# A change to a kernel

A Trainium2 kernel in raw Bass. Each change is traced through the code before it is run; then its result is given, and at the end why.

## The inputs

From the reference program:

~~~python
D_MODEL = 1024
BATCH = 1
SEQ = 2048
DEPTH = 1
DEC_BATCH = 8
DEC_SEQ = 8
PAST_LEN = 4096
PAGE_SIZE = 128
HEAD_DIM = 64
H_A = 4
H_B = 6
H_C = 6
D_A = H_A * HEAD_DIM
D_B = H_B * HEAD_DIM
D_C = H_C * HEAD_DIM
D_MIX = D_A + D_B + D_C
D_FF = 4 * D_MODEL
DILATIONS = ((128, 1), (512, 4), (2048, 16))
MAX_WINDOW = 2048
BLK = 128
MLSTM_CHUNK = 128
RMS_EPS = 1e-6
SB_BIAS_INIT = -8.0
PROJ_SIZES = (D_A, D_A, D_A, D_A, H_A, H_A, D_B, D_B, D_B, D_C, D_C, D_C)
PROJ_COLS = sum(PROJ_SIZES)
kernel_name = 'hymba_mlstm_dilated_stickbreaking_step'
_drawn_inputs = setup_inputs
def setup_inputs(seed: int = 0) -> dict:
    key = jax.random.key(seed)
    ks = jax.random.split(key, 24)
    nrm = jax.random.normal
    n_pages = PAST_LEN // PAGE_SIZE
    n_phys = (DEC_BATCH * n_pages * 5) // 4
    wb = min(MAX_WINDOW, PAST_LEN)
    page_table = jax.random.permutation(ks[9], n_phys)[:DEC_BATCH * n_pages]
    page_table = page_table.reshape(DEC_BATCH, n_pages).astype(jnp.int32)
    return {
        'x_prompt': nrm(ks[0], (BATCH, SEQ, D_MODEL), jnp.float32),
        'x_sample': nrm(ks[1], (DEC_BATCH, DEC_SEQ, D_MODEL), jnp.float32),
        'state_mlstm_c': 0.1 * nrm(ks[2], (DEPTH, DEC_BATCH, H_A, HEAD_DIM, HEAD_DIM), jnp.float32),
        'state_mlstm_n': 0.5 * nrm(ks[3], (DEPTH, DEC_BATCH, H_A, HEAD_DIM), jnp.float32),
        'state_mlstm_m': 0.5 * nrm(ks[4], (DEPTH, DEC_BATCH, H_A), jnp.float32),
        'cache_win_k': nrm(ks[5], (DEPTH, DEC_BATCH, wb, H_B, HEAD_DIM), jnp.float32),
        'cache_win_v': nrm(ks[6], (DEPTH, DEC_BATCH, wb, H_B, HEAD_DIM), jnp.float32),
        'cache_sb_k': nrm(ks[7], (DEPTH, n_phys, PAGE_SIZE, H_C, HEAD_DIM), jnp.float32),
        'cache_sb_v': nrm(ks[8], (DEPTH, n_phys, PAGE_SIZE, H_C, HEAD_DIM), jnp.float32),
        'page_table': page_table,
        'w_in': nrm(ks[10], (DEPTH, D_MODEL, PROJ_COLS), jnp.float32) * D_MODEL ** -0.5,
        'b_igate': 0.1 * nrm(ks[11], (DEPTH, H_A), jnp.float32),
        'b_fgate': 3.0 + 0.1 * nrm(ks[12], (DEPTH, H_A), jnp.float32),
        'b_sb': SB_BIAS_INIT + 0.1 * nrm(ks[21], (DEPTH, H_C), jnp.float32),
        'g_mlstm': 1.0 + 0.05 * nrm(ks[13], (DEPTH, D_A), jnp.float32),
        'w_out': nrm(ks[14], (DEPTH, D_MIX, D_MODEL), jnp.float32) * D_MIX ** -0.5,
        'g_pre_mix': 1.0 + 0.05 * nrm(ks[15], (DEPTH, D_MODEL), jnp.float32),
        'g_post_mix': 1.0 + 0.05 * nrm(ks[16], (DEPTH, D_MODEL), jnp.float32),
        'g_pre_mlp': 1.0 + 0.05 * nrm(ks[17], (DEPTH, D_MODEL), jnp.float32),
        'g_post_mlp': 1.0 + 0.05 * nrm(ks[18], (DEPTH, D_MODEL), jnp.float32),
        'w_up': nrm(ks[19], (DEPTH, D_MODEL, D_FF), jnp.float32) * D_MODEL ** -0.5,
        'w_down': nrm(ks[20], (DEPTH, D_FF, D_MODEL), jnp.float32) * D_FF ** -0.5,
    }
def setup_inputs(seed=0):
    import zlib
    import numpy as np
    out = dict(_drawn_inputs(seed))
    spreads = {}
    factors = {'b_sb': 8.0}
    for name, (base, spread) in spreads.items():
        noise = np.random.default_rng([zlib.crc32(name.encode()), seed]).standard_normal(out[name].shape)
        drawn = base * np.exp(spread * noise) if base else spread * noise
        out[name] = __import__('jax').numpy.asarray(drawn.astype(out[name].dtype))
    for name, factor in factors.items():
        out[name] = (out[name] * factor).astype(out[name].dtype)
    return out
~~~

## The kernel

This version passes the check below. Parts that the changes do not touch are left out, as marked.

~~~python
from contextlib import ExitStack
import concourse.bass as bass
from concourse import mybir
F32 = mybir.dt.float32
F32R = mybir.dt.float32r
I32 = mybir.dt.int32
ALU = mybir.AluOpType
ACT = mybir.ActivationFunctionType
AX = mybir.AxisListType
P = 128
D = 1024
KD = D // P
HD = 64
HA, HB, HC = 4, 6, 6
NA, NB, NC = HA * HD, HB * HD, HC * HD
SEQ = 2048
NT = SEQ // P
DB, DT = 8, 8
NS = DB * DT
# ... lines 20 to 23 left out
PAGES, PAGE = 32, 128
# ... lines 25 to 36 left out
GA, GC, GB = 0, 4, 10
GROUPS = 16
class Mem:
    def __init__(self, nc, ctx, phase, kept=False):
# ... lines 41 to 46 left out
    def sb(self, name, shape, dt=F32):
        return self.ctx.enter_context(self.nc.sbuf_tensor(f"{self.phase}_{name}", shape, dt))
    def at(self, name, shape, place, dt=F32):
        n = 4
        for x in shape[1:]:
            n *= x
        tile = self.nc.alloc_sbuf_tensor_at(f"{self.phase}_{name}", shape, dt, offset=place[0])
        place[0] += -(-n // 32) * 32
        assert place[0] <= place[1]
        return tile
    def ps(self, name, shape):
        return self.ctx.enter_context(self.nc.psum_tensor(f"{self.phase}_{name}", shape, F32))
    def sem(self, name):
        self.sems.append(self.nc.alloc_semaphore(f"{self.phase}_{name}"))
        return self.sems[-1]
# ... lines 62 to 72 left out
def project_phase(nc, A, S, O, F):
    TILES = NT + 1
    WIDE = 3 * NC
    with ExitStack() as ctx:
# ... lines 77 to 85 left out
        ident = m.sb("ident", [P, P])
        X = [m.sb(f"X{i}", [P, D]) for i in range(2)]
        early = [nc.sbuf_base - 8 * D, nc.sbuf_base]
# ... lines 89 to 96 left out
        ms = m.sb("ms", [P, TILES])
# ... lines 98 to 102 left out
        E1, NCH, RX = HD + 1, NT, 3
# ... lines 104 to 181 left out
        y_out = [m.sem(f"y_out{i}") for i in range(2)]
# ... lines 183 to 189 left out
        consts = m.sem("consts")
# ... lines 191 to 309 left out
        def _(sp):
# ... lines 311 to 394 left out
            def result(c):
                sp.wait_ge(yc_ok, c + 1)
                sp.dma_start(S["yT"][0:2, :, c * P:(c + 1) * P].rearrange("g p t -> p g t"), YT[c % 2][:, :, :]).then_inc(y_out[c % 2], 16)
# ... lines 398 to 403 left out
            for v in range(3 * TILES):
# ... lines 405 to 427 left out
                if p == 2 and t == 4:
                    sp.dma_start(O["p_m"][0:1, :], mr[0:1, NCH, :]).then_inc(o_out, 16)
                if p == 2 and t in (5, 7, 9, 11):
                    F.load(sp, S, (t - 5) // 2)
# ... lines 432 to 444 stand in the diff
            for s in range(2):
# ... lines 446 to 541 left out
        def _(dve):
# ... lines 543 to 553 left out
            def low(t):
                dve.wait_ge(hi_ok, t + 1)
                for h in range(2):
                    if t == NT:
                        x = HH[t % 3][:, 4 * h:4 * h + 4, NS:P]
                        ins = dve.tensor_tensor(x, HP[:, h, :].rearrange("p (k t) -> p k t", k=4)[:, :, NS:P], x.bitcast(F32), ALU.subtract)
                        continue
                    ins = dve.tensor_tensor(HL[t % 3][:, 4 * h:4 * h + 4, :], HP[:, h, :].rearrange("p (k t) -> p k t", k=4),
                                            HH[t % 3][:, 4 * h:4 * h + 4, :].bitcast(F32), ALU.subtract)
                ins.then_inc(lo_ok, 1)
                if t == 0:
                    for k in range(2, KD):
                        first_low(k)
                dve.wait_ge(ms_ok, t + 1)
                dve.reciprocal(rs[:, t:t + 1], ms[:, t:t + 1]).then_inc(rs_ok, 1)
# ... lines 569 to 668 left out
            def turned_out(c):
                dve.wait_ge(yt_ok, c + 1)
                if c >= 2:
                    dve.wait_ge(y_out[c % 2], 16 * (c // 2))
                for g in range(2):
                    ins = dve.tensor_copy(YT[c % 2][:, g, :], pY[g][:, 0, :])
                ins.then_inc(yc_ok, 1)
# ... lines 676 to 717 left out
            for t in range(TILES):
# ... lines 719 to 732 left out
                    state(t)
# ... lines 734 to 742 stand in the diff
            def turn_tile(t):
# ... lines 744 to 874 left out
class FirstPair:
    CH = 512
# ... lines 877 to 879 left out
        self.first = self.last - 8 * SEQ - 32
        place = [self.first, self.last]
        self.Q, self.K, self.bsb = m.at("Q", [P, SEQ], place), m.at("K", [P, SEQ], place), m.at("bsb", [P, HC], place)
        self.first_in = [m.sem(f"first_in{i}") for i in range(4)]
# ... lines 884 to 888 left out
def stick_prompt_phase(nc, A, S, O, F):
    CH, QT_ = 512, 4
# ... lines 891 to 893 left out
    LEAD, TURN, NZ, NR, NW, NT_ = 2, 5, 4, 6, 3, 4
# ... lines 895 to 913 left out
        Q = [F.Q, m.sb("Q1", [P, SEQ])]
        K = [F.K, m.sb("K1", [P, SEQ])]
        V = [m.sb(f"V{i}", [P, SEQ // P, P]) for i in range(2)]
        PR = [m.sb(f"PR{i}", [P, QT_, 2, CH + 1]) for i in range(2)]
        W = [m.sb(f"W{i}", [P, QT_, 2, CH]) for i in range(NW)]
        T = [m.sb(f"T{i}", [P, CH]) for i in range(NT_)]
        m.sb("apart", [P, (F.last - nc.sbuf_base + 3) // 4])
        G = [m.sb(f"G{i}", [P, CH]) for i in range(NR)]
        R = [m.sb(f"R{i}", [P, CH + 1]) for i in range(NR)]
        YS = [m.sb(f"YS{i}", [P, CH]) for i in range(2)]
        ident = m.sb("ident", [P, P])
# ... lines 925 to 928 left out
        ZP = [m.ps(f"ZP{i}", [P, CH]) for i in range(NZ)]
# ... lines 930 to 932 left out
        consts = m.sem("consts")
        b_in, first_in = F.b_in, F.first_in
# ... lines 935 to 947 left out
        y_ok = m.sem("y_ok")
        y_out = [m.sem(f"y_out{i}") for i in range(2)]
# ... lines 950 to 1126 left out
def dilated_prompt_phase(nc, A, S, O, T):
# ... lines 1128 to 1176 left out
    with ExitStack() as ctx:
        m = Mem(nc, ctx, "pb")
        Q = [m.sb(f"Q{i}", [P, SEQ]) for i in range(3)]
        K = [m.sb(f"K{i}", [P, SEQ]) for i in range(3)]
# ... lines 1181 to 1190 left out
        FN = m.sb("FN", [P, SEQ])
        RD = m.sb("RD", [P, SEQ])
        mask = m.sb("mask", [P, 2 * P])
        assert nc.sbuf_base <= T.first
        AC = [m.ps(f"AC{i}", [P, 512]) for i in range(4)]
        ST = m.ps("ST", [P, 2, 512])
        SA = m.ps("SA", [P, 2, 512])
        consts = m.sem("consts")
        ones_ok = m.sem("ones_ok")
        qk_in = [m.sem(f"qk_in{i}") for i in range(3)]
        v_in = [m.sem(f"v_in{i}") for i in range(2)]
        m_out = [m.sem(f"m_out{i}") for i in range(2)]
        r_in = [m.sem(f"r_in{i}") for i in range(2)]
# ... lines 1204 to 1206 left out
        first_in = [m.sem(f"first_in{i}") for i in range(4)]
# ... lines 1208 to 1217 left out
        fn_ok = m.sem("fn_ok")
        ln_ok = m.sem("ln_ok")
# ... lines 1220 to 1225 stand in the diff
        def upto(h, j):
            return CY * h + j + 1
        def kept(h):
            return slice(h % 2 * HD, (h % 2 + 1) * HD)
# ... lines 1230 to 1232 left out
        def _(sp):
            def load_qk(h):
                g, d, i = h // 2, slice(h % 2 * HD, (h % 2 + 1) * HD), h % 3
                if h >= 3:
                    sp.wait_ge(st_ok, upto(h - 3, CY - 1))
                if h == 0:
# ... lines 1239 to 1245 stand in the diff
                    for a in range(2):
                        sp.dma_start(dst[a * HD:(a + 1) * HD, :], src[d, 0:SEQ]).then_inc(qk_in[i], 16)
# ... lines 1248 to 1268 left out
            def spread(h):
# ... lines 1270 to 1273 left out
                if h >= 2:
                    sp.wait_ge(sub_ok, upto(h - 2, CY - 1))
                sp.dma_start(MB[s][:, :], row_bcast(S["bm"][h, 2, :], P)).then_inc(mb_in[s], 16)
            def store(h):
                sp.wait_ge(y_ok, 4 * h + 4)
                sp.dma_start(S["yT"][NA // P + h // 2, kept(h), 0:SEQ], RD[kept(h), :]).then_inc(y_out, 16)
            load_qk(0)
            load_qk(1)
            load_v(0)
            for h in range(HB):
# ... lines 1284 to 1301 left out
        def _(pool):
# ... lines 1303 to 1313 left out
            def select(j):
# ... lines 1315 to 1317 left out
                ins = pool.affine_select(out=x[:, :, 0:P], in_=x[:, :, 0:P], compare_op=ALU.is_ge, fill=0.0, base=0,
                                         pattern=[[0, 2], [1, P]], channel_multiplier=-1)
                n = sum(width(b, u) == 2 * P for u in us)
                if n:
                    ins = pool.affine_select(out=x[:, 0:n, P:], in_=x[:, 0:n, P:], compare_op=ALU.is_ge, fill=0.0, base=0,
                                             pattern=[[0, n], [-1, P]], channel_multiplier=1)
                ins.then_inc(sel_ok, 1)
            def output(h, k, selected):
                c = slice(k * 512, (k + 1) * 512)
                pool.wait_ge(rd_ok, 4 * h + k + 1)
                pool.wait_ge(sel_ok, selected)
                pool.tensor_tensor(RD[kept(h), c], FN[kept(h), c], RD[kept(h), c], ALU.mult).then_inc(y_ok, 1)
                pool.wait_ge(y_ok, 4 * h + k + 1)
            for j in range(TOTAL):
# ... lines 1332 to 1341 stand in the diff
                x = EX[j % NE]
# ... lines 1343 to 1390 left out
        def _(dve):
# ... lines 1392 to 1450 left out
                    total(done // CY, (done % CY - 17) // 2)
# ... lines 1452 to 1457 stand in the diff
                return slice(i * HALF, (i + 1) * HALF)
            def natural(a):
                h, (b, us) = a // CY, ahead(a)
# ... lines 1461 to 1506 left out
class SampleState:
# ... lines 1508 to 1510 left out
        place = [nc.sbuf_usable_end // 32 * 32 - 19 * 1024, nc.sbuf_usable_end // 32 * 32]
        self.first = place[0]
# ... lines 1513 to 1515 left out
        self.C0 = m.at("C0", [HD + 1, DB, HA, HD], place)
# ... lines 1517 to 1520 left out
        self.ident = m.at("ident", [P, P], place)
# ... lines 1522 to 1527 left out
        self.y_out = m.sem("y_out")
# ... lines 1529 to 1542 left out
    def build(self, pool):
# ... lines 1544 to 1554 left out
        pool.affine_select(out=self.ident[:, :], in_=self.ident[:, :], compare_op=ALU.not_equal, fill=1.0, base=0,
                           pattern=[[-1, P]], channel_multiplier=1)
        pool.affine_select(out=self.bcol[:, :, :], in_=self.bcol[:, :, :], compare_op=ALU.is_ge, fill=0.0, base=0,
                           pattern=[[-DT, DB], [1, NS]], channel_multiplier=0).then_inc(self.built, 1)
        pool.wait_ge(self.built, 2)
        pool.affine_select(out=self.bcol[:, :, :], in_=self.bcol[:, :, :], compare_op=ALU.is_ge, fill=0.0, base=DT - 1,
                           pattern=[[DT, DB], [-1, NS]], channel_multiplier=0).then_inc(self.built, 1)
        pool.wait_ge(self.built, 3)
        pool.affine_select(out=self.tri[:, :], in_=self.tri[:, :], compare_op=ALU.is_ge, fill=0.0, base=0,
                           pattern=[[1, NS]], channel_multiplier=-1)
        pool.affine_select(out=self.mask[:, :], in_=self.mask[:, :], compare_op=ALU.is_ge, fill=NEG, base=0,
                           pattern=[[-1, NS]], channel_multiplier=1)
        pool.affine_select(out=self.blk[:, :], in_=self.blk[:, :], compare_op=ALU.is_ge, fill=0.0, base=0,
                           pattern=[[-DT, DB]], channel_multiplier=1)
        pool.affine_select(out=self.blast[:, :], in_=self.blast[:, :], compare_op=ALU.is_equal, fill=0.0, base=-(DT - 1),
                           pattern=[[-DT, DB]], channel_multiplier=1).then_inc(self.built, 1)
        pool.wait_ge(self.built, 4)
        pool.affine_select(out=tri, in_=tri, compare_op=ALU.is_ge, fill=0.0, base=0,
                           pattern=[[-DT, n], [0, DT]], channel_multiplier=1)
        pool.affine_select(out=mask, in_=mask, compare_op=ALU.is_ge, fill=NEG, base=DT - 1,
                           pattern=[[DT, n], [0, DT]], channel_multiplier=-1)
        pool.affine_select(out=last, in_=last, compare_op=ALU.is_equal, fill=0.0, base=-(DT - 1),
                           pattern=[[-DT, n], [0, DT]], channel_multiplier=1)
        pool.affine_select(out=self.blk[:, :], in_=self.blk[:, :], compare_op=ALU.is_ge, fill=0.0, base=DT - 1,
                           pattern=[[DT, DB]], channel_multiplier=-1).then_inc(self.built, 1)
# ... lines 1580 to 1583 left out
class CachedWindow:
    NK, TL, HW, STORES = 3, 10, 32, 16 * 5
    def __init__(self, nc, ctx):
        m = Mem(nc, ctx, "cw")
        self.K = [m.sb(f"K{i}", [P, self.TL, NB]) for i in range(self.NK)]
        self.V = [m.sb(f"V{i}", [P, self.TL, NB]) for i in range(self.NK)]
        self.k_in = [m.sem(f"k_in{i}") for i in range(self.NK)]
# ... lines 1591 to 1598 stand in the diff
        pool.memset(fold[:, :], 0.0).then_inc(self.consts, 1)
        pool.wait_ge(self.consts, 1)
        pool.affine_select(out=ident[:, :], in_=ident[:, :], compare_op=ALU.not_equal, fill=1.0, base=0,
                           pattern=[[-1, P]], channel_multiplier=1).then_inc(self.consts, 1)
        for c in range(P // HW):
            pool.wait_ge(self.consts, 2 + c)
            pool.affine_select(out=fold[:, :], in_=fold[:, :], compare_op=ALU.not_equal, fill=1.0, base=-c * HW,
                               pattern=[[-1, HW]], channel_multiplier=1).then_inc(self.consts, 1)
# ... lines 1607 to 1612 left out
def mlstm_sample_phase(nc, A, S, O, W, T):
    E1, ROUNDS = HD + 1, 4
    with ExitStack() as ctx:
        m = Mem(nc, ctx, "ms")
        m.adopt(T.mem)
        m.sb("skip", [P, DB * PAGES])
        C1 = m.sb("C1", [E1, DB, HA, HD])
        YT = m.sb("YT", [P, 2, NS])
        m1 = m.sb("m1", [NS, HA])
        eps = m.sb("eps", [NS, 1])
        gm = T.gm
        CT = m.sb("CT", [P, DB, HA, HD + 1])
        f, nf, ig, lf, bb, aa, am, gg, ng, dn, sq, rs = (
# ... lines 1626 to 1651 left out
        dec_ps, dec_ok, old_ok, new_ps, new_ok = (m.sem(x) for x in ("dec_ps", "dec_ok", "old_ok", "new_ps", "new_ok"))
# ... lines 1653 to 1658 stand in the diff
            pool.memset(CT[:, :, :, :], 0.0).then_inc(zero_ok, 1)
            for g in range(2):
                pool.tensor_tensor(QM[:, g, :, :], T.QT[:, g, None, :].broadcast_to([P, DB, NS]), T.bcol[:, :, :], ALU.mult).then_inc(qm_ok, 1)
            W.build(pool)
# ... lines 1663 to 1671 left out
        def _(sp):
            for b in range(W.NK):
                W.load(sp, b, W.K, A["cache_win_k"], W.k_in)
                W.load(sp, b, W.V, A["cache_win_v"], W.v_in)
            sp.wait_ge(T.y_out, 16 * HB)
            sp.wait_ge(mr_ok, 1)
# ... lines 1678 to 1685 stand in the diff
            def state(q):
                act.wait_ge(turned, q + 1)
                for h in range(2):
                    half = slice(h * HD, (h + 1) * HD)
# ... lines 1690 to 1712 left out
            act.wait_ge(og_a, 2)
# ... lines 1714 to 1719 stand in the diff
            act.wait_ge(ln_ok, 1)
            act.activation(rs[:, :], rs[:, :], ACT.Exp, scale=-0.5).then_inc(rs_ok, 1)
            act.wait_ge(yt_ok, 1)
            for c in range(2):
                act.dma_start(S["yT"][0:2, :, SEQ + c * NS:SEQ + (c + 1) * NS].rearrange("g p t -> p g t"), YT[:, :, :]).then_inc(W.out, 16)
# ... lines 1725 to 1859 left out
class PagedCache:
    NP, NG, EARLY = 8, 4, 4
# ... lines 1862 to 1865 left out
        self.K = [W.K[2], W.K[0], W.K[1], m.sb("K3", [P, self.NP, NC])]
# ... lines 1867 to 1892 left out
def dilated_sample_phase(nc, A, S, O, W, G):
    PAIRS, HT_, TL, HW = 3, 2 * DT, W.TL, 32
    R, KEYS = PAIRS * HW, TL * P
    COLS_ = KEYS + DT
# ... lines 1897 to 1899 left out
    NK, FA, FV = W.NK, (NBANK + 1) // 2, NBANK // 2
    with ExitStack() as ctx:
# ... lines 1902 to 1912 stand in the diff
        nm = [m.sb(f"nm{i}", [R, 1]) for i in range(2)]
        den = [m.sb(f"den{i}", [R, 1]) for i in range(2)]
# ... lines 1915 to 1930 stand in the diff
            pool.wait_ge(G.t_in, 16)
            for i, q in enumerate((3, 0, 1, 2)):
                pages = G.pages_of(mybir.EngineType.Pool, 0, q)
                pool.wait_ge(ok["av"], DB - G.EARLY + i + 1)
                G.load(pool, G.V, A["cache_sb_v"], G.v_in, pages, q)
        @block.sync
        def _(sp):
# ... lines 1938 to 1941 left out
            sp.wait_ge(G.t_in, 16)
            sp.wait_ge(W.out, W.STORES)
            for i, q in enumerate((3, 0, 1, 2)):
                pages = G.pages_of(mybir.EngineType.SP, 0, q)
                sp.wait_ge(ok["kt_ps"], (DB - G.EARLY + i + 1) * NBANK)
# ... lines 1947 to 1955 stand in the diff
                for i in banks:
                    g, (a, n) = i // 3, SPANS[i % 3]
                    act.wait_ge(ok["kt_ps"], b * NBANK + i + 1)
                    act.activation(KT[b % 2][:, g, a * P:(a + n) * P], KTP[0][:, 0:n * P], ACT.Copy).then_inc(ok["kt_a"], 1)
            keys(0, range(0, NBANK, 2))
            for b in range(DB):
# ... lines 1962 to 1968 left out
                act.wait_ge(ok["pt"], 3 * b + 2)
                act.activation(PT[s][:, 4:8, :], PTP[1][:, 0:4 * R].rearrange("p (r c) -> p r c", c=R), ACT.Copy).then_inc(ok["ptc_a"], 1)
                if b and b - 1 + NK < DB:
                    act.wait_ge(ok["av"], b)
# ... lines 1973 to 1985 stand in the diff
                                        QL[half, :, :].rearrange("p g (b t) -> p g b t", t=DT), SCALE, None, ALU.mult)
            ins.then_inc(ok["qd"], 1)
# ... lines 1988 to 1991 left out
                    dve.tensor_copy(KT[b % 2][:, g, a * P:(a + n) * P], KTP[1][:, 0:n * P]).then_inc(ok["kt_v"], 1)
            def output(b):
                dve.wait_ge(ok["av"], b + 1)
                if b >= 2:
                    dve.wait_ge(ok["fold"], b - 1)
                dve.tensor_copy(YS[b % 2][:, :], YP[:, :]).then_inc(ok["ys"], 1)
            def divide(b):
                dve.wait_ge(ok["fold"], b + 1)
                dve.wait_ge(ok["rd"], b + 1)
# ... lines 2001 to 2007 stand in the diff
                if b >= 2:
                    dve.wait_ge(ok["pt"], 3 * (b - 1))
                dve.tensor_tensor_reduce(out=Z[s][:, :], in0=ZP[0:R, 0:COLS_], in1=MW[:, :], scale=1.0, scalar=-3e38,
                                         op0=ALU.add, op1=ALU.max, accum_out=mx[s][:, :]).then_inc(ok["zm"], 1)
                dve.wait_ge(ok["zm"], b + 1)
                dve.tensor_scalar(nm[s][:, :], mx[s][:, :], -1.0, None, ALU.mult).then_inc(ok["nm"], 1)
# ... lines 2014 to 2018 left out
                dve.tensor_copy(PT[s][:, 0:4, :], PTP[0][:, 0:4 * R].rearrange("p (r c) -> p r c", c=R)).then_inc(ok["ptc_v"], 1)
                dve.wait_ge(ok["pt"], 3 * b + 3)
                dve.tensor_copy(PT[s][0:DT, 10, :], PTP[0][0:DT, 2 * R:3 * R])
                dve.tensor_copy(PT[s][:, 8:10, :], PTP[0][:, 0:2 * R].rearrange("p (r c) -> p r c", c=R)).then_inc(ok["ptc_v"], 1)
                if b:
                    divide(b - 1)
                dve.wait_ge(ok["ptc_a"], b + 1)
                dve.reciprocal(rd[s][:, :], PTP[1][0:HW, 4 * R:4 * R + PAIRS]).then_inc(ok["rd"], 1)
# ... lines 2027 to 2036 stand in the diff
            pe.wait_ge(W.consts, 6)
# ... lines 2038 to 2059 left out
            def weights(b):
                s = b % 2
                pe.wait_ge(ok["e"], b + 1)
                for i, (a, n) in enumerate(TB):
# ... lines 2064 to 2074 left out
                    if i == 1:
                        for g in range(PAIRS):
                            ins = pe.matmul(PTP[1][0:HW, 4 * R + g:4 * R + g + 1], ident[0:R, g * HW:(g + 1) * HW], den[s][:, :], start=True, stop=True)
                    ins.then_inc(ok["pt"], 1)
            def values(b):
# ... lines 2080 to 2086 stand in the diff
                    pe.wait_ge(ok["ys"], b)
                for quad in range(0, TL + 1, 4):
                    for g in range(PAIRS):
                        for j in range(quad, min(quad + 4, TL + 1)):
# ... lines 2091 to 2095 left out
                ins.then_inc(ok["av"], 1)
            def folded(b):
                pe.wait_ge(ok["ys"], b + 1)
                pe.wait_ge(ok["kt_v"], min(b + 3, DB) * FV)
# ... lines 2100 to 2105 stand in the diff
                logits(b)
                if b + 1 < DB:
                    turn(b + 1)
# ... lines 2109 to 2123 stand in the diff
    BANKS = 3
    FROM_ACT = (0, 2, 4)
    with ExitStack() as ctx:
        m = Mem(nc, ctx, "sc")
# ... lines 2128 to 2130 left out
        QL = m.sb("QL", [P, PAIRS, NS])
        KN = m.sb("KN", [P, PAIRS, NS])
# ... lines 2133 to 2138 left out
        EE = m.sb("E", [P, NP, C])
# ... lines 2140 to 2142 left out
        T = [m.sb(f"T{i}", [P, NP, PAIRS, HW]) for i in range(2)]
        SI = m.sb("SI", [P, DB, C])
        YS = m.sb("YS", [P, DB, NC])
        YN = m.sb("YN", [P, DB, PAIRS, HT_])
        YA = m.sb("YA", [P, PAIRS, NS])
# ... lines 2148 to 2155 stand in the diff
        ZT = m.ps("ZT", [P, 4 * P])
        Z2 = [m.ps(f"Z2{i}", [P, 4 * P]) for i in range(2)]
        APB = m.ps("AP", [P, 512])
        YP = m.ps("YP", [P, NC])
        consts = m.sem("consts")
        passed = m.sem("passed")
        passed_pool = m.sem("passed_pool")
        q_in = m.sem("q_in")
        b_in = m.sem("b_in")
        new_in = m.sem("new_in")
# ... lines 2166 to 2168 left out
        kt_ps = m.sem("kt_ps")
        kt_a = m.sem("kt_a")
        kt_v = m.sem("kt_v")
# ... lines 2172 to 2183 left out
        av_ok = m.sem("av_ok")
# ... lines 2185 to 2191 stand in the diff
        def copied(eng, u):
            a = sum((6 * (u // 6) + j) <= u for j in FROM_ACT) + len(FROM_ACT) * (u // 6)
            if u % 6 in FROM_ACT:
                eng.wait_ge(kt_a, a)
            else:
                eng.wait_ge(kt_v, u + 1 - a)
        AP_ = APB[:, 0:NP * C].rearrange("p (r c) -> p r c", c=C)
        FIN = APB[:, NP * C:NP * C + C].rearrange("p (g c) -> p g c", g=PAIRS)
        def folded(n):
# ... lines 2201 to 2228 stand in the diff
                    wait_apart(pool, av_ok, b * NG + (q - NG + 1), passed_pool)
                    G.load(pool, VP, A["cache_sb_v"], v_in, pages, q)
# ... lines 2231 to 2243 left out
        def _(act):
# ... lines 2245 to 2267 left out
            for n in range(N):
# ... lines 2269 to 2282 left out
                if n == 0:
# ... lines 2284 to 2289 stand in the diff
        @block.vector
        def _(dve):
# ... lines 2292 to 2335 left out
            dve.tensor_copy(BB[:, 1:NP, :], BB[:, 0:1, :].broadcast_to([P, NP - 1, C])).then_inc(bb_ok, 1)
            dve.wait_ge(bb_ok, 1)
# ... lines 2338 to 2344 stand in the diff
            dve.wait_ge(zn_ok, 2)
# ... lines 2346 to 2390 left out
        def _(pe):
            def new_logits():
                pe.wait_ge(qd_ok, 1)
                for g in range(PAIRS):
# ... lines 2395 to 2401 stand in the diff
                pe.wait_ge(new_in, 16)
                pe.wait_ge(tn_ok, 1)
                for g in range(PAIRS):
                    ins = pe.matmul(APB[:, g * P:(g + 1) * P].rearrange("p (b c) -> p b c", c=HT_), VN[:, g * P:(g + 1) * P],
# ... lines 2406 to 2449 left out
            def values(n):
# ... lines 2451 to 2455 left out
                for quad in range(0, NP, 4):
                    for g in range(PAIRS):
                        for c in range(4):
                            ins = pe.matmul(YP[c * HW:(c + 1) * HW, g * P:(g + 1) * P], T[s][:, quad + c, g, :], VP[q][:, quad + c, g * P:(g + 1) * P],
# ... lines 2460 to 2466 stand in the diff
            for n in range(N):
# ... lines 2468 to 2489 left out
class FirstChunk:
    CH, H, EARLY = 704, 352, 3
# ... lines 2492 to 2495 left out
        H, low, top = self.H, -(-nc.sbuf_base // 32) * 32, nc.sbuf_usable_end // 32 * 32
        self.TH, self.TL = [None] * 4, [None] * 4
        self.first = top - 8 * 7 * 4 * H
# ... lines 2499 to 2502 left out
        self.low = low
# ... lines 2504 to 2511 left out
        self.ahead = top - 12 * D
        early = [self.ahead, top]
        self.W = [m.at(f"W{i}", [P, D], early) for i in range(2)]
# ... lines 2515 to 2526 left out
        for half in range(2):
# ... lines 2528 to 2556 left out
def mix_out_phase(nc, A, S, O, E):
    with ExitStack() as ctx:
# ... lines 2559 to 2561 left out
        W = E.W + [m.sb(f"W{i}", [P, D]) for i in range(2, 6)]
# ... lines 2563 to 2567 left out
        ident = m.sb("ident", [P, P])
# ... lines 2569 to 2574 left out
        H = [m.sb(f"H{i}", [P, KD, P]) for i in range(2)]
# ... lines 2576 to 2584 left out
        consts = m.sem("consts")
# ... lines 2586 to 2694 left out
        def _(dve):
            def low(t):
# ... lines 2697 to 2706 stand in the diff
            dve.wait_ge(g_in, 32)
# ... lines 2708 to 2767 left out
def mlp_phase(nc, A, S, O, E):
    CH, H = 704, 352
    NCH = (SEQ + NS) // CH
    TILES = NT + 1
    PAIRS, GRP = KF // 2, 2
    NG = PAIRS // GRP
# ... lines 2774 to 2818 left out
        TH, TL, WU, wu_in = E.TH, E.TL, E.WU, E.wu_in
        m.sb("apart", [P, (E.low + 16 * D - nc.sbuf_base + 3) // 4])
        g_post = m.sb("g_post", [P, D])
        eps = m.sb("eps", [P, 1])
        ident = m.sb("ident", [P, P])
# ... lines 2824 to 2837 left out
        consts = m.sem("consts")
# ... lines 2839 to 2866 left out
        y_ok = m.sem("y_ok")
        y_out = m.sem("y_out")
# ... lines 2869 to 3145 left out
            def low(w):
                if w >= len(units):
                    return
                dve.wait_ge(wh_ok, w + 1)
                dve.tensor_tensor(WL[w % RW][:, :, :], weight_block(w), WH[w % RW][:, :, :].bitcast(F32), ALU.subtract).then_inc(wl_ok, 1)
# ... lines 3151 to 3306 left out
def build(nc, A, O):
    S = {name: nc.dram_tensor(f"scratch_{name}", shape, F32).ap() for name, shape in (
        ("nat", (TP, NATC)),
        ("xh", (NT + 1, P, D)),
        ("xl", (NT + 1, P, D)),
        ("qkT", (GROUPS, P, TP)),
        ("bm", (HB, 3, SEQ)),
# ... lines 3314 to 3317 left out
    with ExitStack() as whole:
        E = FirstChunk(nc, whole)
        with ExitStack() as ctx:
            F = FirstPair(nc, ctx)
            project_phase(nc, A, S, O, F)
            stick_prompt_phase(nc, A, S, O, F)
        with ExitStack() as ctx:
            with ExitStack() as inner:
                T = SampleState(nc, inner)
                dilated_prompt_phase(nc, A, S, O, T)
                W = CachedWindow(nc, ctx)
# ... lines 3329 to 3335 stand in the diff
        ("state_c", "state_mlstm_c", (DB, HA, HD, HD)), ("state_n", "state_mlstm_n", (DB, HA, HD)),
# ... lines 3337 to 3357 left out
    arrays, A, O = {}, {}, {}
# ... lines 3359 to 3364 left out
        O[name] = nc.dram_tensor(f"out_{name}", shape, F32, kind="ExternalOutput").ap()
# ... lines 3366 to 3368 left out
~~~

## The check

Each version is built for the chip and then run in the instruction-level simulator with its race detector on. The run must end, and the outputs must be finite and agree with the reference within bounds. A version can fail by a data race, a semaphore race, a deadlock, NaN or inf, wrong values, a read of memory that it has not written, or a refusal by the build. The simulator fills memory that was never written with NaN and refuses most reads of bytes that still belong to an earlier tile.

## Change 1, to the kernel above

~~~diff
--- before.py
+++ after.py
@@ -432,13 +432,14 @@
                 if p == 2 and t == 13:
                     sp.dma_start(F.bsb[:, :], row_bcast(A["b_sb"], P)).then_inc(F.b_in, 16)
             store(3 * TILES - 1)
-            for c in range(NCH - 3, NCH):
+            for c in range(NCH - 3, NCH - 1):
                 result(c)
             sp.wait_ge(uc_ok, 1)
             for odd in range(2):
                 cols = slice(odd * HD, (odd + 1) * HD)
                 sp.dma_start(O["p_c"].rearrange("(a b) e d -> b e a d", b=2)[odd], UC[0:HD, odd:HA:2, cols]).then_inc(o_out, 16)
                 sp.dma_start(O["p_n"].rearrange("(a b) d -> b a d", b=2)[odd:odd + 1], UC[HD:E1, odd:HA:2, cols]).then_inc(o_out, 16)
+            result(NCH - 1)
             sp.wait_ge(o_out, 16 * 5)
             for s in range(2):
                 sp.wait_ge(y_out[s], 16 * (NCH // 2))
@@ -734,9 +735,9 @@
                 if 2 <= t:
                     turned_out(t - 2)
                 heads(v, 1)
-            turned_out(NCH - 1)
             dve.wait_ge(tail, 1)
             dve.tensor_copy(UC[0:E1, :, :], pU[0:E1, :, :]).then_inc(uc_ok, 1)
+            turned_out(NCH - 1)
         @block.tensor
         def _(pe):
             pe.wait_ge(consts, 2)
@@ -1220,6 +1221,7 @@
         rd_ok = m.sem("rd_ok")
         y_ok = m.sem("y_ok")
         y_out = T.y_out
+        print('pb',nc.sbuf_base,nc.sbuf_usable_end,T.first)
         block = ctx.enter_context(nc.Block())
         def found(a):
             return ST if a < LEAD and a % 2 else SA
@@ -1239,7 +1241,7 @@
                     for c in range(4):
                         cols = slice(c * 512, (c + 1) * 512)
                         for dst, src in ((Q[0], S["qkT"][GB]), (K[0], S["qkT"][GB + 3])):
-                            for a in range(2):
+                            for a in range(2 if c or dst is Q[0] else 0):
                                 sp.dma_start(dst[a * HD:(a + 1) * HD, cols], src[d, cols]).then_inc(first_in[c], 16)
                     return
                 for dst, src in ((Q[i], S["qkT"][GB + g]), (K[i], S["qkT"][GB + 3 + g])):
@@ -1332,10 +1334,12 @@
                 select(j)
                 if j >= CY and j % CY in (8, 10, 12, 14):
                     output(j // CY - 1, (j % CY - 8) // 2, j + 1)
-            for k in range(4):
+            for k in range(2):
                 output(HB - 1, k, TOTAL)
         @block.scalar
         def _(act):
+            for a in range(2):
+                act.dma_start(K[0][a * HD:(a + 1) * HD, 0:512], S["qkT"][GB + 3][0:HD, 0:512]).then_inc(first_in[0], 16)
             act.preload_act_table_set("natural_log_exp_and_others")
             def weights(j):
                 b, us = pair(j)
@@ -1452,6 +1456,11 @@
             for done in range(TOTAL - LAG - 2, TOTAL):
                 if done % CY in (17, 19, 21, 23):
                     total(done // CY, (done % CY - 17) // 2)
+            for k in range(2, 4):
+                c = slice(k * 512, (k + 1) * 512)
+                dve.wait_ge(rd_ok, 4 * HB - 4 + k + 1)
+                dve.wait_ge(fn_ok, 4 * HB - 4 + k + 1)
+                dve.tensor_tensor(RD[kept(HB - 1), c], FN[kept(HB - 1), c], RD[kept(HB - 1), c], ALU.mult).then_inc(y_ok, 1)
         @block.tensor
         def _(pe):
             def rows(i):
@@ -1591,8 +1600,19 @@
         self.v_in = [m.sem(f"v_in{i}") for i in range(self.NK)]
         self.ident = m.sb("ident", [P, P])
         self.fold = m.sb("fold", [P, self.HW])
+        self.QL = m.sb("QL", [P, 3, NS])
+        self.KN = m.sb("KN", [P, 3, NS])
+        self.MW = m.sb("MW", [96, self.TL * P + DT])
+        self.YA = m.sb("YA", [P, 3, NS])
         self.consts = m.sem("consts")
         self.out = m.sem("out")
+        self.q_in = m.sem("q_in")
+        self.mask_in = m.sem("mask_in")
+        self.y_out = m.sem("y_out")
+    def queries(self, eng, A, S):
+        for g, x in ((GB, self.QL), (GB + 3, self.KN)):
+            eng.dma_start(x[:, :, :], S["qkT"][g:g + 3, :, SEQ:SEQ + NS].rearrange("g p t -> p g t")).then_inc(self.q_in, 16)
+        eng.dma_start(self.MW[:, :], A["window_mask"]).then_inc(self.mask_in, 16)
     def build(self, pool):
         ident, fold, HW = self.ident, self.fold, self.HW
         pool.memset(ident[:, :], 0.0)
@@ -1653,6 +1673,7 @@
         inter, intra, num_v, h_ok, hs_ok, ssq_ok, ln_ok, rs_ok = (
             m.sem(x) for x in ("inter", "intra", "num_v", "h_ok", "hs_ok", "ssq_ok", "ln_ok", "rs_ok"))
         y2_ok, y3_ok, yt_ps, yt_ok = (m.sem(x) for x in ("y2_ok", "y3_ok", "yt_ps", "yt_ok"))
+        print('ms',nc.sbuf_base,T.first)
         block = ctx.enter_context(nc.Block())
         @block.gpsimd
         def _(pool):
@@ -1678,8 +1699,8 @@
             sp.dma_start(O["s_m"][:, :], m1[0:NS:DT, :]).then_inc(W.out, 16)
             for h in range(HA):
                 sp.wait_ge(new_ok, h + 1)
+            sp.dma_start(O["s_n"].rearrange("(a b) h d -> a b h d", a=1), C1[HD:E1, :, :, :]).then_inc(W.out, 16)
             sp.dma_start(O["s_c"].rearrange("b h e d -> e (b h) d"), C1[0:HD, :, :, :].rearrange("e b h d -> e (b h) d")).then_inc(W.out, 16)
-            sp.dma_start(O["s_n"].rearrange("(a b) h d -> a b h d", a=1), C1[HD:E1, :, :, :]).then_inc(W.out, 16)
         @block.scalar
         def _(act):
             act.preload_act_table_set("natural_log_exp_and_others")
@@ -1714,6 +1735,7 @@
             act.activation(OG[:, :, :], OG[:, :, :], ACT.Exp, scale=-1.0).then_inc(og_ok, 1)
             act.wait_ge(dec_ps, 1)
             act.activation(dec[:, :, :], pB[0:E1, 64:64 + DB * HA].rearrange("p (b h) -> p b h", b=DB), ACT.Copy).then_inc(dec_ok, 1)
+            W.queries(act, A, S)
             act.wait_ge(eps_ok, 1)
             act.wait_ge(ssq_ok, 1)
             act.activation(rs[:, :], sq[:, :], ACT.Ln, scale=1.0 / HD, bias=eps[:, :]).then_inc(ln_ok, 1)
@@ -1902,11 +1924,8 @@
         m = Mem(nc, ctx, "sd")
         K, V, k_in, v_in = W.K, W.V, W.k_in, W.v_in
         KT = [m.sb(f"KT{i}", [P, PAIRS, KEYS]) for i in range(2)]
-        QL = m.sb("QL", [P, PAIRS, NS])
-        KN = m.sb("KN", [P, PAIRS, NS])
         VN = m.sb("VN", [DT, DB, NB])
         QD = m.sb("QD", [P, DB, PAIRS, HW])
-        MW = m.sb("MW", [R, COLS_])
         Z = [m.sb(f"Z{i}", [R, COLS_]) for i in range(2)]
         PT = [m.sb(f"PT{i}", [P, TL + 1, R]) for i in range(2)]
         mx = [m.sb(f"mx{i}", [R, 1]) for i in range(2)]
@@ -1915,16 +1934,18 @@
         rd = [m.sb(f"rd{i}", [HW, PAIRS]) for i in range(2)]
         YS = [m.sb(f"YS{i}", [P, NB]) for i in range(2)]
         YN = m.sb("YN", [HW, DB, PAIRS, P])
-        YA = m.sb("YA", [P, PAIRS, NS])
-        ident, fold = W.ident, W.fold
+        ident, fold, QL, KN, MW, YA = W.ident, W.fold, W.QL, W.KN, W.MW, W.YA
         KTP = [m.ps(f"KTP{i}", [P, 4 * P]) for i in range(2)]
         ZP = m.ps("ZP", [P, 3 * 4 * P])
         PTP = [m.ps(f"PTP{i}", [P, 4 * P]) for i in range(2)]
         YP = m.ps("YP", [P, NB])
-        names = ["q_in", "new_in", "qd", "qdz", "kt_ps", "kt_a", "kt_v", "z", "zm", "nm", "e", "pt", "ptc_a", "ptc_v", "rd", "av", "ys", "fold", "yn", "fin", "y"]
+        EB, C0 = 5, 1288
+        early = ZP[:, C0:C0 + EB * PAIRS * HT_].rearrange("p (b g c) -> p g b c", g=PAIRS, b=EB)
+        late = PTP[1][:, 0:PAIRS * (DB - EB) * HT_].rearrange("p (b g c) -> p g b c", g=PAIRS, b=DB - EB)
+        names = ["new_in", "qd", "qdz", "kt_ps", "kt_a", "kt_v", "z", "zm", "nm", "e", "pt", "ptc_a", "ptc_v", "rd", "av", "ys", "fold", "yn", "fin", "y"]
         ok = {x: m.sem(x + "_ok") for x in names}
         passed = m.sem("passed")
-        y_out = m.sem("y_out")
+        print('sd',nc.sbuf_base,nc.sbuf_usable_end)
         block = ctx.enter_context(nc.Block())
         @block.gpsimd
         def _(pool):
@@ -1947,9 +1968,6 @@
                 G.load(sp, G.K, A["cache_sb_k"], G.k_in, pages, q)
         @block.scalar
         def _(act):
-            for g, x in ((GB, QL), (GB + 3, KN)):
-                act.dma_start(x[:, :, :], S["qkT"][g:g + 3, :, SEQ:SEQ + NS].rearrange("g p t -> p g t")).then_inc(ok["q_in"], 16)
-            act.dma_start(MW[:, :], A["window_mask"]).then_inc(ok["new_in"], 16)
             act.dma_start(VN[:, :, :], O["s_wv"][:, WIN - DT:WIN, :].rearrange("b t c -> t b c")).then_inc(ok["new_in"], 16)
             act.preload_act_table_set("natural_log_exp_and_others")
             def keys(b, banks):
@@ -1973,13 +1991,12 @@
                     W.load(act, b - 1 + NK, V, A["cache_win_v"], v_in)
             act.wait_ge(ok["y"], 1)
             for c in range(2):
-                act.dma_start(S["yT"][2:5, :, SEQ + c * NS:SEQ + (c + 1) * NS].rearrange("g p t -> p g t"), YA[:, :, :]).then_inc(y_out, 16)
-            act.wait_ge(y_out, 32)
+                act.dma_start(S["yT"][2:5, :, SEQ + c * NS:SEQ + (c + 1) * NS].rearrange("g p t -> p g t"), YA[:, :, :]).then_inc(W.y_out, 16)
         @block.vector
         def _(dve):
             dve.memset(QD[:, :, :, :], 0.0).then_inc(ok["qdz"], 1)
             dve.wait_ge(ok["qdz"], 1)
-            dve.wait_ge(ok["q_in"], 32)
+            dve.wait_ge(W.q_in, 32)
             for h in range(2):
                 half = slice(h * HD, (h + 1) * HD)
                 ins = dve.tensor_scalar(QD[half, :, :, h * DT:(h + 1) * DT].rearrange("p b g t -> p g b t"),
@@ -2001,7 +2018,7 @@
                 dve.tensor_tensor(YN[:, b, :, :], KTP[1][0:HW, 0:NB].rearrange("p (g c) -> p g c", g=PAIRS),
                                   rd[b % 2][:, :, None].broadcast_to([HW, PAIRS, P]), ALU.mult).then_inc(ok["yn"], 1)
             keys(0)
-            dve.wait_ge(ok["new_in"], 32)
+            dve.wait_ge(W.mask_in, 16)
             for b in range(DB):
                 s = b % 2
                 dve.wait_ge(ok["z"], b + 1)
@@ -2027,10 +2044,10 @@
             output(DB - 1)
             divide(DB - 1)
             dve.wait_ge(ok["fin"], 1)
-            fin = PTP[1][:, 0:PAIRS * DB * HT_].rearrange("p (g b c) -> p g b c", g=PAIRS, b=DB)
-            for h in range(2):
-                half = slice(h * HD, (h + 1) * HD)
-                ins = dve.tensor_copy(YA[half, :, :].rearrange("p g (b t) -> p g b t", t=DT), fin[half, :, :, h * DT:(h + 1) * DT])
+            for fin, b, e in ((early, 0, EB), (late, EB, DB)):
+                for h in range(2):
+                    half = slice(h * HD, (h + 1) * HD)
+                    ins = dve.tensor_copy(YA[half, :, b * DT:e * DT].rearrange("p g (b t) -> p g b t", t=DT), fin[half, :, :, h * DT:(h + 1) * DT])
             ins.then_inc(ok["y"], 1)
         @block.tensor
         def _(pe):
@@ -2080,7 +2097,7 @@
                 s = b % 2
                 pe.wait_ge(v_in[b % NK], (b // NK + 1) * 48)
                 if b == 0:
-                    pe.wait_ge(ok["new_in"], 32)
+                    pe.wait_ge(ok["new_in"], 16)
                 pe.wait_ge(ok["ptc_v"], 2 * b + 2)
                 pe.wait_ge(ok["ptc_a"], b + 1)
                 if b:
@@ -2100,6 +2117,12 @@
                 if b:
                     pe.wait_ge(ok["yn"], b)
                 pe.matmul(KTP[1][0:HW, 0:NB], fold[:, :], YS[b % 2][:, :], start=True, stop=True).then_inc(ok["fold"], 1)
+            def final(b):
+                pe.wait_ge(ok["yn"], b + 1)
+                for g in range(PAIRS):
+                    out = early[:, g, b, :] if b < EB else late[:, g, b - EB, :]
+                    ins = pe.matmul(out, YN[0:HT_, b, g, :], ident[0:HT_, 0:HT_], start=True, stop=True)
+                return ins
             turn(0)
             pe.wait_ge(ok["qd"], 1)
             for b in range(DB):
@@ -2109,15 +2132,15 @@
                 weights(b)
                 if b:
                     folded(b - 1)
+                if 2 <= b < EB + 2:
+                    final(b - 2)
                 values(b)
+            pe.wait_ge(ok["rd"], DB)
+            for b in range(EB, DB - 1):
+                final(b)
             folded(DB - 1)
-            pe.wait_ge(ok["yn"], DB)
-            fin = PTP[1][:, 0:PAIRS * DB * HT_].rearrange("p (g b c) -> p g b c", g=PAIRS, b=DB)
-            for g in range(PAIRS):
-                for b in range(DB):
-                    ins = pe.matmul(fin[:, g, b, :], YN[0:HT_, b, g, :], ident[0:HT_, 0:HT_], start=True, stop=True)
-            ins.then_inc(ok["fin"], 1)
-def stick_sample_phase(nc, A, S, O, G, E):
+            final(DB - 1).then_inc(ok["fin"], 1)
+def stick_sample_phase(nc, A, S, O, W, G, E):
     NP, PAIRS, HT_ = G.NP, 3, 2 * DT
     NG, C = PAGES // NP, PAIRS * HT_
     N, HW = DB * NG, 32
@@ -2148,8 +2171,7 @@
         ZN = [m.sb(f"ZN{i}", [NS, DB, C]) for i in range(2)]
         EN, AN, TN = (m.sb(x, [NS, DB, C]) for x in ("EN", "AN", "TN"))
         maskn = m.sb("maskn", [NS, DB, HT_])
-        ident = m.sb("ident", [P, P])
-        fold = m.sb("fold", [P, HW])
+        ident, fold = W.ident, W.fold
         ntri = m.sb("ntri", [P, P])
         nones = m.sb("nones", [P, P])
         KTP = [m.ps(f"KTP{i}", [P, 4, P]) for i in range(BANKS)]
@@ -2185,7 +2207,7 @@
         ys_ok = m.sem("ys_ok")
         fin_ok = m.sem("fin_ok")
         yc_ok = m.sem("yc_ok")
-        assert nc.sbuf_base <= E.ahead
+        print('sc',nc.sbuf_base,E.ahead)
         y_out = E.s_out
         block = ctx.enter_context(nc.Block())
         qs, ks = S["qkT"][GC:GC + 3, :, SEQ:SEQ + NS], S["qkT"][GC + 3:GC + 6, :, SEQ:SEQ + NS]
@@ -2201,28 +2223,19 @@
             return n // NG - 1 if n % NG == 1 and n > NG else None
         @block.gpsimd
         def _(pool):
-            pool.memset(ident[:, :], 0.0)
-            pool.memset(fold[:, :], 0.0)
             pool.memset(maskn[:, :, :], 0.0)
             for t in (ntri, nones):
                 ins = pool.memset(t[:, :], -1.0)
             ins.then_inc(consts, 1)
             pool.wait_ge(consts, 1)
-            pool.affine_select(out=ident[:, :], in_=ident[:, :], compare_op=ALU.not_equal, fill=1.0, base=0,
-                               pattern=[[-1, P]], channel_multiplier=1).then_inc(consts, 1)
             pool.affine_select(out=ntri[:, :], in_=ntri[:, :], compare_op=ALU.is_ge, fill=0.0, base=0,
                                pattern=[[-1, P]], channel_multiplier=1).then_inc(consts, 1)
-            pool.wait_ge(consts, 3)
             new = maskn[:, :, :].rearrange("p b (h t) -> p b h t", h=2)
             pool.affine_select(out=new, in_=new, compare_op=ALU.is_ge, fill=NEG, base=0,
                                pattern=[[-DT, DB], [0, 2], [0, DT]], channel_multiplier=1).then_inc(consts, 1)
-            pool.wait_ge(consts, 4)
+            pool.wait_ge(consts, 3)
             pool.affine_select(out=new, in_=new, compare_op=ALU.is_gt, fill=NEG, base=0,
                                pattern=[[DT, DB], [0, 2], [1, DT]], channel_multiplier=-1).then_inc(consts, 1)
-            for c in range(P // HW):
-                pool.wait_ge(consts, 5 + c)
-                pool.affine_select(out=fold[:, :], in_=fold[:, :], compare_op=ALU.not_equal, fill=1.0, base=-c * HW,
-                                   pattern=[[-1, HW]], channel_multiplier=1).then_inc(consts, 1)
             with pool.Fori(1, DB) as b:
                 for q in range(NG):
                     pages = G.pages_of(mybir.EngineType.Pool, b, q)
@@ -2284,6 +2297,7 @@
                     act.wait_ge(an_ok, 1)
                     act.activation(TN[:, :, :], AN[:, :, :], ACT.Exp).then_inc(tn_ok, 1)
             weights(N - 1)
+            act.wait_ge(W.y_out, 32)
             for half in range(2):
                 act.wait_ge(yc_ok, 1)
                 act.dma_start(S["yT"][5:8, :, SEQ + half * NS:SEQ + (half + 1) * NS].rearrange("g p t -> p g t"), YA[:, :, :]).then_inc(y_out, 16)
@@ -2338,7 +2352,7 @@
             dve.wait_ge(zp_ok, 1)
             dve.tensor_tensor(ZN[0][:, :, :], AP_[0:NS, :, :], BB[0:NS, :, :], ALU.add).then_inc(zn_ok, 1)
             dve.wait_ge(zn_ok, 1)
-            dve.wait_ge(consts, 5)
+            dve.wait_ge(consts, 4)
             for g in range(PAIRS):
                 ins = dve.tensor_tensor(ZN[1][:, :, g * HT_:(g + 1) * HT_], ZN[0][:, :, g * HT_:(g + 1) * HT_], maskn[:, :, :], ALU.add)
             ins.then_inc(zn_ok, 1)
@@ -2395,7 +2409,7 @@
                     ins = pe.matmul(AP_[0:NS, :, g * HT_:(g + 1) * HT_], KN[:, g, :], QD[:, :, g, 0:HT_], start=True, stop=True)
                 ins.then_inc(zp_ok, 1)
             def new_sums():
-                pe.wait_ge(consts, 9)
+                pe.wait_ge(consts, 2)
                 pe.wait_ge(si_ok, 1)
                 pe.matmul(AP_[0:NS, :, :], ntri[0:NS, 0:NS], SI[0:NS, :, :], start=True, stop=True).then_inc(ap_ok, 1)
             def new_values():
@@ -2460,7 +2474,6 @@
                                             start=(q == 0 and quad == 0 and g == 0), stop=(q == NG - 1 and quad == NP - 4),
                                             skip_group_check=True)
                 ins.then_inc(av_ok, 1)
-            pe.wait_ge(consts, 2)
             turn(0, (0, 1, 2))
             new_logits()
             turn(0, (3, 4, 5))
@@ -2697,10 +2710,11 @@
                 s = t % 2
                 dve.wait_ge(yh_ok, t + 1)
                 dve.tensor_tensor(YL[s][:, :, :], y_tile(t)[:, :, :], YH[s][:, :, :].bitcast(F32), ALU.subtract).then_inc(yl_ok, 1)
-            low(0)
             for half in range(2):
                 cols = slice(half * 512, half * 512 + 512)
                 for k in range(KD):
+                    if half == 0 and k == 1:
+                        low(0)
                     dve.wait_ge(wh_ok, half * KD + k + 1)
                     dve.tensor_tensor(WL[:, k, cols], W[k][:, cols], WH[:, k, cols].bitcast(F32), ALU.subtract).then_inc(wl_ok, 1)
             low(1)
@@ -3329,7 +3343,7 @@
                 mlstm_sample_phase(nc, A, S, O, W, T)
             G = PagedCache(nc, ctx, W, A["cache_sb_k"].shape[0])
             dilated_sample_phase(nc, A, S, O, W, G)
-            stick_sample_phase(nc, A, S, O, G, E)
+            stick_sample_phase(nc, A, S, O, W, G, E)
         mix_out_phase(nc, A, S, O, E)
         mlp_phase(nc, A, S, O, E)
 _INS = [("x_prompt", "x_prompt", (SEQ, D)), ("x_sample", "x_sample", (NS, D)),
~~~

### Trace

1. Hunks in order.
 - project: SP stores `result(15)` after the UC stores; DVE runs `turned_out(15)` after the `UC` copy.
 - dilated prompt: a print; two of the `K[0]` first-column loads move from SP to ACT, on `first_in[0]`; Pool's last `output` loop drops from 4 trips to 2; DVE gains trips k=2,3, which increment `y_ok`.
 - CachedWindow: gains `QL, KN, MW, YA`, semaphores `q_in, mask_in, y_out`, and `queries`.
 - mlstm sample: a print; the s_n/s_c stores swap; ACT issues `W.queries`.
 - dilated sample: buffers now come from W; `early` sits in ZP and `late` in PTP[1]; `final(b)` is spread over the loop; the y_out wait leaves.
 - stick sample: `ident, fold` come from W; consts are renumbered; a space assert becomes a print; ACT waits for `W.y_out`.
 - mix_out: `low(0)` moves to after the first weight.
 - build: passes W.

2. Project. NCH is 16. SP does results 13 and 14, waits `uc_ok`, issues the UC stores, then `result(15)`, which waits `yc_ok` 16. DVE waits `tail`, copies UC, increments `uc_ok`, then runs `turned_out(15)`. SP and DVE meet these in the same order. The closing `y_out[s]` wait of 128 still counts 8 stores per slot. Could PE need `yc_ok` 16 before `tail`? Chunk 15 is the last chunk, so no later transpose would wait for it; PE's lines are left out.

3. The `K[0]` loads. Before, c=0 gave four DMAs, 64 on `first_in[0]`. Now SP gives two (the Q ones) and ACT two, again 64. For h=0 the slice `d` is 0:64, matching ACT's `[0:HD, 0:512]`. Only the full 64 means anything, and that total is kept if the unprinted wait asks for it.

4. The split multiply, data side. DVE takes k=2,3 of h=5 with `rd_ok` waits 23 and 24 and `fn_ok` waits 23 and 24. Pool takes columns 0:1024 and DVE 1024:2048 of the same 64 partitions, so the bytes are disjoint. All operands are in SBUF. The store waits `y_ok` ≥ 24, the sum of all Pool and DVE increments, so it cannot start early.

5. The split multiply, semaphore side. `output` ends with `pool.wait_ge(y_ok, 4 * h + k + 1)`, Pool's wait on its own increment. While Pool was the sole incrementer, value 21 meant exactly its trip k=0 of h=5. Now DVE does `.then_inc(y_ok, 1)` too. Does anything hold DVE's k=2 until Pool has passed its waits for 21 and 22? DVE waits only `rd_ok` 23 and `fn_ok` 23; neither is incremented by Pool's multiply in the printed lines.
 Start from 20, after h=4. Pool issues k=0 after `rd_ok` 21 and `sel_ok` TOTAL. If Pool is still in that multiply when `rd_ok` reaches 23, DVE's k=2 may finish first and take `y_ok` to 21. Pool's wait for 21 then passes on DVE's increment, with its own multiply still running. In the other order, Pool's increment meets it. So one wait can be met by either of two unordered increments, and the same holds for 22. Pool's next multiply touches other columns, so the values survive, but this is a semaphore race as the check defines it.

6. Could DVE's increments also disturb store(4), which waits 20? Pool issues output(4,3) at j%CY = 14 of head 5, before its later selects. DVE's last totals come at done%CY = 17 and beyond, and the work behind them needs those selects. That one appears ordered.

7. `early` in ZP. COLS_ is 1288, so logits fill 0:1288; early takes 1288 + 5·48 = 1528 of 1536, inside bank 2. DVE reads bank 2 for `zm`. The Trainium skill's PSUM page says that a TensorE write and a VectorE read on one bank and quadrant at once collide even at disjoint columns. `final(b-2)` comes after `weights(b)`, which waits `ok["e"]` b+1, and that exponential consumes Z after `zm` b+1. The next read waits for logits(b+1), later on PE. A start flag of later logits clears bits, not data, and every final is a lone start/stop matmul. Closed.

8. `final` waits. At b=2 it wants `yn` 1: divide(0) runs in DVE's trip 1 and needs fold 1, issued in PE's trip 1. At b=6, final(4) wants `yn` 5, already required by folded(5). After the loop, `rd` 8 covers the reciprocal's read of PTP[1], and DVE waited `ptc_a` 8 first, which covers ACT's. Late uses columns 0:144. final(7) follows folded(7) and waits `yn` 8. No cycle.

9. YA. The copies pair [64,3,5,8] and [64,3,3,8] on both sides. The yT DMAs read W.YA, which outlives the stick phase, and ACT there waits `W.y_out` 32.

10. Early queries. QL, KN and MW are in W, above which the mlstm tiles are allocated. DVE waits `q_in` 32 before QD, `mask_in` 16 guards MW, and PE waits `qd` before it uses KN. `new_in` now counts only VN, 16.

11. Stick sample consts: memsets 1, ntri 2, mask 3 and 4. The waits of 2 (ntri) and 4 (maskn) match. W.ident and W.fold were complete at `W.consts` 6, awaited by PE in the previous phase.

12. Space. W grows by 768·3 + 5152 = 7456 bytes; the dilated sample phase gives the same back. The stick sample phase saves only 640, so its base rises by 6816, and `assert nc.sbuf_base <= E.ahead` is gone. Past `E.ahead`, the last tiles would share bytes with the early weights. The total cannot be formed, since many of its tile lines are left out; this stays an open doubt.

13. mix_out: DVE takes `wh_ok` 1 before `yh_ok` 1. A cycle would need ACT to hold wh 1 until `yl_ok`; its lines are left out, and nothing printed suggests that.

14. Weighing. The fault of step 5 shows in the printed lines on every schedule as an unordered pair, and comes before the phases with the space doubt. The forecast is that the race detector reports `y_ok` in the dilated prompt phase: Pool's waits for 21 and 22 against DVE's increments.

Verdict before the run: it fails with a semaphore race (chance of passing: 10 in 100).

### Result

The version failed with a semaphore race.

~~~text
SemaphoreRace: DVE (I-16110) increments semaphore 151:pb_y_ok from 22 to 23 and is not ordered after Pool (I-14549)'s wait for it >= 21, which can be met by Pool (I-14546) (incremented it to 21) and also by this update: on hardware the wait may pass after either.
~~~

## Trying a fix

Step 5 found this fault. The message's DVE (I-16110) is the k=2 multiply taking `pb_y_ok` from 22 to 23, and Pool's wait for 21 (I-14549) is meant for Pool's own I-14546. DVE needs its own count, which `store` also awaits; making DVE wait for 22 would serialise the split.

~~~diff
--- before.py
+++ after.py
@@ -1221,4 +1221,5 @@
         rd_ok = m.sem("rd_ok")
         y_ok = m.sem("y_ok")
+        yd_ok = m.sem("yd_ok")
         y_out = T.y_out
         print('pb',nc.sbuf_base,nc.sbuf_usable_end,T.first)
@@ -1278,5 +1279,9 @@
                 sp.dma_start(MB[s][:, :], row_bcast(S["bm"][h, 2, :], P)).then_inc(mb_in[s], 16)
             def store(h):
-                sp.wait_ge(y_ok, 4 * h + 4)
+                if h == HB - 1:
+                    sp.wait_ge(y_ok, 4 * h + 2)
+                    sp.wait_ge(yd_ok, 2)
+                else:
+                    sp.wait_ge(y_ok, 4 * h + 4)
                 sp.dma_start(S["yT"][NA // P + h // 2, kept(h), 0:SEQ], RD[kept(h), :]).then_inc(y_out, 16)
             load_qk(0)
@@ -1461,5 +1466,5 @@
                 dve.wait_ge(rd_ok, 4 * HB - 4 + k + 1)
                 dve.wait_ge(fn_ok, 4 * HB - 4 + k + 1)
-                dve.tensor_tensor(RD[kept(HB - 1), c], FN[kept(HB - 1), c], RD[kept(HB - 1), c], ALU.mult).then_inc(y_ok, 1)
+                dve.tensor_tensor(RD[kept(HB - 1), c], FN[kept(HB - 1), c], RD[kept(HB - 1), c], ALU.mult).then_inc(yd_ok, 1)
         @block.tensor
         def _(pe):
~~~

Pool alone now increments `y_ok`, ending at 22, and DVE alone increments `yd_ok`, ending at 2; the last store awaits both, so all four column blocks are written. A left-out wait for 24 on `y_ok` would deadlock, and one more semaphore is taken. The larger risk is a fault hidden so far: the space beyond `E.ahead` in the stick sample phase, whose total cannot be formed. Passing is still more likely. Chance of passing: 77 in 100.

The patched version failed with a data race.

~~~text
RaceCondition: Single-core race (core 0)
READ(sc_ntri) without proper synchronization with prior op WRITE(fc_W1_65) that updates fc_w_in1 to 16, but this READ only waited on fc_w_in1 >= 0. The prior op is SDMA packets on HWDGE queue of SP (qSPDynamicHW) engines 0,1,2,3,4,5,6,7,8,9,10,11,12,13,14,15 (#840 on engine 0).
Prior Instruction I-21233 :  SP DMACopy out=[dt.float32@fc_W1_65_set:[[1024, 128], [1, 1024]]] in=[dt.float32@in_w_out_set+131072:[[1024, 128], [1, 1024]]] queue=qSPDynamicHW mode=Copy oob_is_err=True cce_op=AluOpType.bypass single_packet=False ant_dge_precooked=True  update:S[fc_w_in1]+=16
[cut]
~~~

### A second try, on top of the first

The `y_ok` race is gone; the overflow that it hid now shows. The message, cut at its end, has SP's load I-21233 writing `fc_W1_65` unordered with a read of `sc_ntri`, so the tiles share bytes. `E.W` starts at `E.ahead`. The four tiles added to `CachedWindow` take 7456 bytes, dropping `ident` and `fold` returns 640, and the base rises 6816; the change had replaced the assert with a print. A repair must free at least 6816 bytes. `W.K` has `TL` = 10 rows, while `K3` beside it in `G.K` has `NP` = 8, so rows 8 and 9 are likely idle. One row holds 384 floats, exactly `DB * C`. Moving `ZN`, `EN`, `AN` and `TN` there frees 7680 bytes, keeping every prefetch; the assert returns.

~~~diff
--- before.py
+++ after.py
@@ -2174,6 +2174,6 @@
         YN = m.sb("YN", [P, DB, PAIRS, HT_])
         YA = m.sb("YA", [P, PAIRS, NS])
-        ZN = [m.sb(f"ZN{i}", [NS, DB, C]) for i in range(2)]
-        EN, AN, TN = (m.sb(x, [NS, DB, C]) for x in ("EN", "AN", "TN"))
+        ZN = [W.K[0][0:NS, NP + i, :].rearrange("p (b c) -> p b c", c=C) for i in range(2)]
+        EN, AN, TN = (W.K[k][0:NS, NP + i, :].rearrange("p (b c) -> p b c", c=C) for k, i in ((1, 0), (1, 1), (2, 0)))
         maskn = m.sb("maskn", [NS, DB, HT_])
         ident, fold = W.ident, W.fold
@@ -2213,5 +2213,5 @@
         fin_ok = m.sem("fin_ok")
         yc_ok = m.sem("yc_ok")
-        print('sc',nc.sbuf_base,E.ahead)
+        assert nc.sbuf_base <= E.ahead
         y_out = E.s_out
         block = ctx.enter_context(nc.Block())
~~~

The original phase met the assert, so its base plus 6816 minus 7680 ends at least 864 bytes below `E.ahead`, and no stick tile reaches the early weights. The new risk is a left-out load or read that touches rows 8 or 9 of `W.K`, or a left-out use that accepts a tile but not a view; `K3` with 8 rows speaks against the first. A further hidden fault in a later phase is possible, yet passing is more likely. Chance of passing: 80 in 100.

The patched version passed the check.

The pass bears out both repairs together: DVE's separate `yd_ok` count and the freed stick sample space, with the assert met. That rows 8 and 9 of `W.K` are idle there was a guess at left-out loads and reads; the run gives it no contradiction. The second try's lower bound was too strong: a repair must free only what the stack ran past `E.ahead`, and 6816 bytes is enough for certain because the original phase met the assert. The patch cures both faults and keeps the split multiply and the prefetches. The mlstm sample phase still only prints its base beside `T.first`, where an assert would guard it. The patched version was not run on a chip.

## Why change 1 failed

The rule behind the first message is that a wait may not be one that an increment it did not count can also meet in place of one that it did, unless that increment is ordered after the wait or after the increments that the wait counted. DVE's increments are ordered after neither. Before the change Pool alone raised `y_ok`, so its own waits were exact.

By the code, a wait passed early there does no harm: Pool's next multiply is on columns 512:1024, disjoint from 0:512 and from DVE's 1024:2048, and `store` needed all four increments.

The second fault is one of space. A tile placed at a fixed offset for a later phase may be loaded while an earlier phase runs, so that phase's stack must keep clear of its bytes, unless the load is ordered after the last use of the shared bytes. `assert nc.sbuf_base <= E.ahead` held that before the change, and a print holds nothing. SP's early weight loads are in left-out lines, but the message shows that the load into `fc_W1_65` and the read of `sc_ntri` touch the same bytes with no wait between them. This fault is real on a chip, since constants can be overwritten.

The trace in hindsight. Steps 5 and 12 decided it. Step 5 found the semaphore race; the message names the wait for 21, and the one for 22 is not named. Step 4 rightly found that the data was safe at a total of 24. Step 12 counted the growth, saw the assert gone and left the total open; the first try's run settled that the stick tiles did pass `E.ahead`. The order that step 14 forecast, race first and space later, held. Steps 2, 3, 6 and 13 lean partly on left-out lines: PE's transposes, the `first_in` wait, the work behind the totals, and ACT's loop in mix_out. The patched version, which leaves those places alone, passed.

To carry over. When part of a loop moves to another engine but keeps its completion semaphore, check every intermediate wait on that semaphore, the old engine's waits on its own increments included, and not only the final total. When a change lets tiles live longer and turns a space assert into a print, take the overlap as likely until the growth is paid back.
